# A change to a kernel

A Trainium2 kernel in Tile. Each change is traced through the code before it is run; then its result is given, and at the end why.

## The inputs

From the reference program:

~~~python
D_MODEL = 1024
BATCH = 1
SEQ = 512
DEPTH = 2
N_MIXERS = 2
N_A = (DEPTH + 1) // 2
N_B = DEPTH // 2
MLA_HEADS = 16
MLA_Q_RANK = 512
MLA_KV_RANK = 256
MLA_NOPE = 64
MLA_ROPE = 32
MLA_V = 64
MLA_IN = MLA_Q_RANK + MLA_KV_RANK + MLA_ROPE
DSA_HEADS = 16
DSA_KV_HEADS = 4
DSA_GROUP = DSA_HEADS // DSA_KV_HEADS
DSA_HEAD_DIM = 64
IDX_HEADS = 8
IDX_DIM = 64
TOPK_MAX = 256
DSA_IN = (DSA_HEADS * DSA_HEAD_DIM + 2 * DSA_KV_HEADS * DSA_HEAD_DIM
          + IDX_HEADS * IDX_DIM + IDX_DIM + IDX_HEADS)
MEM_LEN = 256
XA_HEADS = 4
XA_HEAD_DIM = D_MODEL // XA_HEADS
FFN_HIDDEN = -(-8 * D_MODEL // (3 * 256)) * 256
REL_BUCKETS = 32
REL_MAX_DIST = 128
Q_BLOCK = 128
ROPE_BASE = 10000.0
LN_EPS = 1e-5
RMS_EPS = 1e-6
ALPHA = (2 * DEPTH) ** 0.25
BETA = (8 * DEPTH) ** -0.25
kernel_name = "hybrid_mla_dsa_deepnorm_block"
gather_rows = jax.vmap(lambda table, idx: table[idx])
_drawn_inputs = setup_inputs
def setup_inputs(seed: int = 0) -> dict:
    key = jax.random.key(seed)
    ks = jax.random.split(key, 24)
    f32 = jnp.float32
    def w(k, shape, fan_in, scale=1.0):
        return jax.random.normal(k, shape, f32) * (fan_in ** -0.5) * scale
    x = jax.random.normal(ks[0], (BATCH, SEQ, D_MODEL), f32)
    mem = jax.random.normal(ks[1], (BATCH, MEM_LEN, D_MODEL), f32)
    offset = jax.random.randint(ks[2], (BATCH, 1), 0, 1024, dtype=jnp.int32)
    positions = (offset + jnp.arange(SEQ, dtype=jnp.int32)[None, :]).astype(jnp.int32)
    rel_bias = jax.random.normal(ks[3], (REL_BUCKETS, DSA_HEADS), f32) * 0.5
    return {
        "x": x,
        "mem": mem,
        "positions": positions,
        "rel_bias": rel_bias,
        "mla_w_in": w(ks[4], (N_A, D_MODEL, MLA_IN), D_MODEL),
        "mla_q_norm": 1.0 + 0.01 * jax.random.normal(ks[5], (N_A, MLA_Q_RANK), f32),
        "mla_w_uq": w(ks[6], (N_A, MLA_Q_RANK, MLA_HEADS * (MLA_NOPE + MLA_ROPE)), MLA_Q_RANK),
        "mla_kv_norm": 1.0 + 0.01 * jax.random.normal(ks[7], (N_A, MLA_KV_RANK), f32),
        "mla_w_ukv": w(ks[8], (N_A, MLA_KV_RANK, MLA_HEADS * (MLA_NOPE + MLA_V)), MLA_KV_RANK),
        "mla_w_o": w(ks[9], (N_A, MLA_HEADS * MLA_V, D_MODEL), MLA_HEADS * MLA_V, BETA),
        "dsa_w_in": w(ks[10], (N_B, D_MODEL, DSA_IN), D_MODEL),
        "dsa_w_o": w(ks[11], (N_B, DSA_HEADS * DSA_HEAD_DIM, D_MODEL), DSA_HEADS * DSA_HEAD_DIM, BETA),
        "xa_w_q": w(ks[12], (DEPTH, D_MODEL, D_MODEL), D_MODEL),
        "xa_w_kv": w(ks[13], (DEPTH, D_MODEL, 2 * D_MODEL), D_MODEL),
        "xa_w_o": w(ks[14], (DEPTH, D_MODEL, D_MODEL), D_MODEL, BETA),
        "ffn_w_in": w(ks[15], (DEPTH, D_MODEL, 2 * FFN_HIDDEN), D_MODEL),
        "ffn_w_down": w(ks[16], (DEPTH, FFN_HIDDEN, D_MODEL), FFN_HIDDEN, BETA),
        "ln_g": 1.0 + 0.01 * jax.random.normal(ks[17], (DEPTH, 3, D_MODEL), f32),
        "ln_b": 0.01 * jax.random.normal(ks[18], (DEPTH, 3, D_MODEL), f32),
    }
def setup_inputs(seed=0):
    import zlib
    import numpy as np
    out = dict(_drawn_inputs(seed))
    spreads = {}
    factors = {'mla_q_norm': 8.0, 'mla_kv_norm': 8.0}
    for name, (base, spread) in spreads.items():
        noise = np.random.default_rng([zlib.crc32(name.encode()), seed]).standard_normal(out[name].shape)
        drawn = base * np.exp(spread * noise) if base else spread * noise
        out[name] = __import__('jax').numpy.asarray(drawn.astype(out[name].dtype))
    for name, factor in factors.items():
        out[name] = (out[name] * factor).astype(out[name].dtype)
    return out
~~~

## The kernel

This version passes the check below. Parts that the changes do not touch are left out, as marked.

~~~python
import math
from contextlib import ExitStack
import numpy as np
import concourse.bass as bass
import concourse.tile as tile
from concourse import mybir
from concourse.masks import make_identity
from concourse._compat import with_exitstack
F32 = mybir.dt.float32
FR = mybir.dt.float32r
I32 = mybir.dt.int32
AF = mybir.ActivationFunctionType
ALU = mybir.AluOpType
AX = mybir.AxisListType
PSUM = bass.MemoryType.PSUM
DRAM = bass.MemoryType.DRAM
P = 128
S = 512
D = 1024
NT = S // P
NK = D // P
MEM = 256
FFN = 2816
NJ = FFN // P
FFN_GROUPS = ((0, 4), (4, 8), (8, 12), (12, 16), (16, 22))
NG = len(FFN_GROUPS) - 1
FS = FFN_GROUPS[NG][0] * P
ALPHA = 4.0 ** 0.25
LN_EPS = 1e-5
RMS_EPS = 1e-6
BIG = 2.0 ** 100
TOPK = 128
GW = 640
WARM = 8
INV_FREQ = [1.0, 0.5623413324356079, 0.3162277638912201, 0.17782793939113617,
# ... lines 36 to 38 left out
BUCKET_LO = [0, 1, 2, 3, 4, 5, 6, 7, 8, 9, 10, 11, 12, 13, 14, 15, 16, 19, 21, 24, 27, 31, 35, 40,
# ... lines 40 to 48 left out
    lo = np.array(BUCKET_LO, np.float32)
    hi = np.concatenate([lo[1:], [np.float32(3e38)]])
    lo[0] = -3e38
# ... lines 52 to 54 left out
    oh = ((d[None] >= lo[:, None]) & (d[None] < hi[:, None])).astype(np.float32)
    return c, oh
@with_exitstack
def tile_hybrid_mla_dsa_deepnorm_block(ctx: ExitStack, tc: tile.TileContext, A: dict, out: bass.AP):
    nc = tc.nc
    cp = ctx.enter_context(tc.tile_pool(name="cp", bufs=1))
    wp = ctx.enter_context(tc.tile_pool(name="wp", bufs=5))
    tp = ctx.enter_context(tc.tile_pool(name="tp", bufs=2))
    pp = ctx.enter_context(tc.tile_pool(name="pp", bufs=4, space=PSUM))
    dp = ctx.enter_context(tc.tile_pool(name="dp", bufs=1, space=DRAM))
    uid = [0]
    def nm(s):
        uid[0] += 1
        return f"{s}_{uid[0]}"
    def t2(dt=F32, shape=(P, 512)):
        return tp.tile(list(shape), dt, tag="t2", name=nm("t2"), bufs=37)
    def t8(dt=FR, shape=(P, 4, 512)):
        return tp.tile(list(shape), dt, tag="t8", name=nm("t8"), bufs=9)
    def small(n=1):
        return tp.tile([P, n], F32, tag="sm", name=nm("sm"), bufs=32)
    def bank(tag, shape=(P, 512)):
        return pp.tile(list(shape), F32, tag=tag, name=nm("ps"))
    def split(h, l, src, eng=None):
        nc.scalar.copy(h, src)
        (eng or nc.vector).tensor_tensor(l, src, h.bitcast(F32), op=ALU.subtract)
    def split_pe(h, l, ps):
        nc.scalar.copy(h, ps)
        nc.tensor.matmul(ps, identn, h, start=False, stop=True, skip_group_check=True)
        nc.scalar.copy(l, ps)
    def chunk(src, shape, eng=None):
        n = int(np.prod(shape[1:]))
        raw = wp.tile([P, 1024], F32, tag="raw", name=nm("raw"), bufs=4)
        nc.sync.dma_start(raw[:, :n], src)
        h = wp.tile([P, 1024], FR, tag="wh", name=nm("wh"))
        l = wp.tile([P, 1024], FR, tag="wl", name=nm("wl"))
        split(h[:, :n], l[:, :n], raw[:, :n], eng)
        if len(shape) == 2:
            return h[:, :n], l[:, :n]
        k = shape[1]
        return (h[:, :n].rearrange("p (k m) -> p k m", k=k), l[:, :n].rearrange("p (k m) -> p k m", k=k))
    def mm3(ps, st, mv, start, stop, more=False):
        nc.tensor.matmul(ps, st[0], mv[0], start=start, stop=False, skip_group_check=more)
        nc.tensor.matmul(ps, st[0], mv[1], start=False, stop=False, skip_group_check=more)
        nc.tensor.matmul(ps, st[1], mv[0], start=False, stop=stop, skip_group_check=more)
    ident = cp.tile([P, P], F32, name="ident")
    make_identity(nc, ident)
    warm = pp.tile([P, 512], F32, tag="b", name="warm")
    for _ in range(WARM):
        nc.tensor.matmul(warm[:, 0:P], ident, ident, start=True, stop=True)
    identr = cp.tile([P, P], FR, name="identr")
    nc.vector.tensor_copy(identr, ident)
    identn = cp.tile([P, P], FR, name="identn")
# ... lines 107 to 111 left out
    cst = cp.tile([P, 8], F32, name="cst")
    mhalf = cp.tile([P, 1], F32, name="mhalf")
    nc.gpsimd.memset(mhalf, -0.5)
    X = [None, None]
    def x_of(tt):
        return X[tt // 2][:, tt % 2]
    def load_x(src):
        for i in range(2):
            X[i] = t8(F32, (P, 2, D))
            nc.sync.dma_start(X[i], src[2 * P * i:2 * P * i + 2 * P, :].rearrange("(t p) d -> p t d", p=P))
    xsp = dp.tile([S, D], F32, name="xsp")
    scr = dp.tile([5, 16, P, GW], F32, name="scr")
    vscr = dp.tile([16, GW], F32, name="vscr")
    flag = cp.tile([1, 1], I32, name="flag")
    ones = cp.tile([P, 1], F32, name="ones")
    nc.gpsimd.memset(ones, 1.0)
    def hi_lo(src, rows, cols):
        res = []
        for op, arg in ((ALU.arith_shift_right, 16), (ALU.bitwise_and, 0xFFFF)):
            i_ = t2(I32)
            f_ = t2()
            nc.vector.tensor_scalar(i_[:rows, :cols], src, arg, None, op0=op)
            nc.vector.tensor_copy(f_[:rows, :cols], i_[:rows, :cols])
            res.append(f_)
        return res
    raw_x = [t8(F32) for _ in range(2)]
    raw_w = [wp.tile([P, 4, 256], F32, tag="raw", name=nm("raw"), bufs=4) for _ in range(2)]
    xr = A["xT"].rearrange("c p (k t) -> c p k t", k=2)
    wr = A["w_ckv"].rearrange("c p (k m) -> c p k m", k=4)
    for i in range(2):
        nc.sync.dma_start(raw_x[0][:, i], xr[0, :, i])
        nc.scalar.dma_start(raw_w[0][:, 2 * i:2 * i + 2], wr[0, :, 2 * i:2 * i + 2])
    nc.sync.dma_start(raw_x[0][:, 2:4], xr[1])
    nc.scalar.dma_start(raw_w[1], wr[1])
    nc.sync.dma_start(raw_x[1][:, 0:2], xr[2])
    nc.sync.dma_start(raw_x[1][:, 2:4], xr[3])
    NR, NC = 73, 7
    def general_bias():
        yield
        pn = t2(I32)
        for i in range(2):
# ... lines 153 to 170 left out
        with tc.If(r != 0):
            pk_, pq_ = t2(I32), tp.tile([P, NT], I32, tag="sm", name=nm("sm"), bufs=32)
# ... lines 173 to 216 left out
        for oh, (lo, hi) in zip(ohs, cols):
            nc.sync.dma_start(oh[0:32, 0:hi - lo], A["onehot"][:, lo:hi])
        yield
        for oh, (lo, hi) in zip(ohs, cols):
# ... lines 221 to 226 left out
    def bias_rows(h):
        dst = scr[0, h]
        nc.sync.dma_start(bass.AP(tensor=dst.tensor, offset=dst.offset, ap=[[GW + 1, P], [1, GW - 1]]),
                          vscr[h:h + 1, 0:GW - 1].broadcast_to((P, GW - 1)))
    def rstd_of(var, scale, eps):
        a = small()
        nc.gpsimd.tensor_scalar(a, var, scale, eps, op0=ALU.mult, op1=ALU.add)
        b = small()
        nc.gpsimd.tensor_tensor(b, a, mhalf, op=ALU.pow)
        return b
    def k_of(tiles, k):
        h, l = tiles[k // 4]
        return h[:, k % 4], l[:, k % 4]
    def load_ln(i, j):
        gb = t8(F32, (P, 2, D))
        nc.sync.dma_start(gb[:, 0], A["ln_g"][i, j:j + 1].broadcast_to((P, D)))
        nc.sync.dma_start(gb[:, 1], A["ln_b"][i, j:j + 1].broadcast_to((P, D)))
        return gb
    LASTS = (((0, 512), (512, 1024)), ((0, 704), (704, 1024)))
    TAIL = ((0, 256), (256, 512))
    class Norm:
        def __init__(self, gb, last=False, spill=False):
            self.gb, self.last, self.spill = gb, last, spill
            self.stats = {}
            self.XT = None if last else [(t8(), t8()) for _ in range(2)]
        def stat(self, tt, n, c0=0, c1=512):
            if tt not in self.stats:
                self.stats[tt] = small(24)
                self.ns = {**getattr(self, "ns", {}), tt: 0}
            i = self.ns[tt]
            self.ns[tt] += 1
            nc.vector.bn_stats(self.stats[tt][:, 6 * i:6 * i + 6], x_of(tt)[:, 512 * n + c0:512 * n + c1])
        def finish(self, tt):
# ... lines 260 to 288 left out
            if self.spill:
                nc.sync.dma_start(xsp[P * tt:P * tt + P, :], x_of(tt))
    def residual(ps, tt, n, first, c0=0, c1=512):
        x = x_of(tt)[:, 512 * n + c0:512 * n + c1]
        ps = ps[:, c0:c1]
        if first:
            nc.vector.scalar_tensor_tensor(x, x, ALPHA, ps, op0=ALU.mult, op1=ALU.add)
        else:
            nc.vector.tensor_tensor(x, x, ps, op=ALU.add)
    def out_proj(src, w, kc, norm, first):
        nk = 2 * kc
        for n in range(2):
            ws = [chunk(w(n, c), (P, 2, 512)) for c in range(kc)] if n else None
            if n == 0:
                ps = [bank("b") for _ in range(NT)]
                for c in range(kc):
                    wh, wl = chunk(w(n, c), (P, 2, 512))
                    for i in range(2):
                        k = 2 * c + i
                        sh, sl = src(k)
                        for tt in range(NT):
                            ts_ = slice(P * tt, P * tt + P)
                            mm3(ps[tt], (sh[:, ts_], sl[:, ts_]), (wh[:, i], wl[:, i]), k == 0, k == nk - 1)
                for tt in range(NT):
                    residual(ps[tt], tt, n, first)
                    if norm:
                        norm.stat(tt, n)
            else:
                for tt in range(NT):
                    ts_ = slice(P * tt, P * tt + P)
                    parts = TAIL if norm.last and tt == NT - 1 else ((0, 512),)
                    for c0, c1 in parts:
                        p1 = bank("b")
                        for k in range(nk):
                            sh, sl = src(k)
                            wh, wl = ws[k // 2]
                            mm3(p1[:, c0:c1], (sh[:, ts_], sl[:, ts_]), (wh[:, k % 2, c0:c1], wl[:, k % 2, c0:c1]), k == 0, k == nk - 1)
                        if tt and c0 == 0:
                            norm.finish(tt - 1)
                        residual(p1, tt, n, first, c0, c1)
                        norm.stat(tt, n, c0, c1)
                norm.finish(NT - 1)
    HALVES = ((0, 256), (256, 512))
    def proj(ps, w, XT, cols):
        for k in range(NK):
            xh, xl = k_of(XT, k)
            mm3(ps[:, cols[0]:cols[1]], (w[0][:, k], w[1][:, k]),
                (xh[:, cols[0]:cols[1]], xl[:, cols[0]:cols[1]]), k == 0, k == NK - 1)
    def proj_tiles(ws, XT, halves):
        pss = [bank("a") for _ in ws]
        if halves:
            for cols in HALVES:
                for ps, w in zip(pss, ws):
                    proj(ps, w, XT, cols)
        else:
            for ps, w in zip(pss, ws):
                proj(ps, w, XT, (0, 512))
        return pss
    class Softmax:
        def __init__(self, parts):
            self.parts = parts
            self.nb, self.sm = small(4), small(4)
        def exp(self, i, src, scale, in1=None):
            Sx, nb = self.parts[i], self.nb[:, i:i + 1]
            if in1 is not None:
                nc.vector.tensor_tensor_reduce(out=Sx, in0=src, in1=in1, op0=ALU.add, op1=ALU.min,
                                               scale=-scale, scalar=3e38, accum_out=nb)
                src, scale = Sx, -1.0
            else:
                nc.vector.tensor_reduce(nb, src, axis=AX.X, op=ALU.max)
                nc.vector.tensor_scalar(nb, nb, -scale, None, op0=ALU.mult)
            nc.scalar.activation(Sx, src, AF.Exp, bias=nb, scale=scale, accum_out=self.sm[:, i:i + 1])
        def bcast(self, dst):
            rc = small(4)
            nc.vector.reciprocal(rc, self.sm)
            nc.gpsimd.tensor_copy(dst, rc.unsqueeze(2).broadcast_to((P, 4, 64)))
            return self.parts
        def normalise(self):
            rc = small(4)
            nc.vector.reciprocal(rc, self.sm)
            for i, Sx in enumerate(self.parts):
                nc.vector.tensor_scalar(Sx, Sx, rc[:, i:i + 1], None, op0=ALU.mult)
            return self.parts
    def ts_of(tt):
        return slice(P * tt, P * tt + P)
    XT = [(t8(), t8()) for _ in range(2)]
# ... lines 375 to 377 left out
    def trig():
# ... lines 379 to 384 left out
        for _ in range(2):
# ... lines 386 to 390 left out
        MAGIC = 1.5 * 2.0 ** 23
# ... lines 392 to 410 left out
    TK, T0, T1 = t2(), t2(), t2()
# ... lines 412 to 414 left out
    for c in range(4):
        h, l = XT[c // 2]
        rx, rw = raw_x[c // 2], raw_w[c // 2]
        if c % 2 == 0:
            wh = wp.tile([P, 4, 256], FR, tag="wh", name=nm("wh"))
            wl = wp.tile([P, 4, 256], FR, tag="wl", name=nm("wl"))
        step = 1 if c == 0 else 2
# ... lines 422 to 443 left out
    steps = trig()
    def rms_t(ps, n, tt, g, dst):
        jk = t2()
        ss = small()
        nc.scalar.activation(jk[:, :n], ps[:, :n], AF.Square, accum_out=ss)
        rs = rstd_of(ss, 1.0 / n, RMS_EPS)
        cn = t2()
        nc.vector.scalar_tensor_tensor(cn[:, :n], ps[:, :n], rs, g, op0=ALU.mult, op1=ALU.mult)
        pt = bank("b", (P, 4, P))
        for k in range(n // P):
            nc.tensor.transpose(pt[:, k], cn[:, P * k:P * k + P], ident)
        ts_ = slice(P * tt, P * tt + P)
        split(dst[0][:, :, ts_], dst[1][:, :, ts_], pt[:, 0:n // P])
    MSC = 96.0 ** -0.5
    wts = {}
    V = {}
    OF = {}
# ... lines 461 to 469 left out
        ts_ = slice(P * kt, P * kt + P)
# ... lines 471 to 476 left out
        ps = bank("a")
# ... lines 478 to 506 left out
        pr, e = h // 2, h % 2
# ... lines 508 to 524 left out
        nc.vector.tensor_tensor(tq, pq, (T0, T1)[e], op=ALU.mult)
# ... lines 526 to 528 left out
    def mla_scores(h, q):
# ... lines 530 to 533 left out
        for qt in range(NT):
            n = P * (qt + 1)
            N = max(n, 256)
# ... lines 537 to 541 left out
    def mla_t(h, sx):
        pr, e = h // 2, h % 2
        if e == 0:
            OF[pr] = t2(), t2(F32, (P, 4, 2, 64))
        of, rb = OF[pr]
        Ss = sx.bcast(rb[:, :, e])
        PT = []
# ... lines 549 to 562 left out
        pr, e = h // 2, h % 2
        of, rb = OF[pr]
# ... lines 565 to 591 left out
    for h in range(16):
        PT = mla_t(h, Ss.pop(h))
# ... lines 594 to 600 left out
        if h == 0:
            next(table)
        else:
            bias_rows(h - 1)
    bias_rows(15)
    load_x(A["x"])
    def load_mem():
        m = []
        for c in range(2):
            raw = wp.tile([P, 4, 256], F32, tag="raw", name=nm("raw"), bufs=4)
            nc.sync.dma_start(raw, A["memT"][c])
            for i in range(2):
                h, l = t2(FR, (P, 2, 256)), t2(FR, (P, 2, 256))
                split(h, l, raw[:, 2 * i:2 * i + 2])
                m += [(h[:, 0], l[:, 0]), (h[:, 1], l[:, 1])]
        return m
    def xa_kv(i, hd, m):
        pk = bank("a", (P, 2, 256))
        for dt in range(2):
            wh, wl = chunk(A["xa_k"][i, 2 * hd + dt], (P, NK, P))
            for k in range(NK):
                mm3(pk[:, dt], (wh[:, k], wl[:, k]), m[k], k == 0, k == NK - 1)
        Kt = (t2(FR, (P, 2, 256)), t2(FR, (P, 2, 256)))
        split(Kt[0], Kt[1], pk)
        ws = [chunk(A["xa_v"][i, hd, c], (P, 4, 256)) for c in range(2)]
        pv = bank("a", (P, 2, 256))
        for mt in range(2):
            for k in range(NK):
                ms = slice(P * mt, P * mt + P)
                w = ws[k // 4]
                mm3(pv[:, mt], (m[k][0][:, ms], m[k][1][:, ms]), (w[0][:, k % 4], w[1][:, k % 4]), k == 0, k == NK - 1)
        Vt = (t2(FR, (P, 2, 256)), t2(FR, (P, 2, 256)))
        split(Vt[0], Vt[1], pv)
        return Kt, Vt
    def cross(i, XT, m, kv0):
        OT = []
        kvs = {0: kv0}
        def q_proj(hd):
            ws = [chunk(A["xa_q"][i, 2 * hd + dt], (P, NK, P)) for dt in range(2)]
            pq = proj_tiles(ws, XT, hd == 0)
            Q = []
            for dt in range(2):
                q = (t2(FR), t2(FR))
                split(q[0], q[1], pq[dt])
                Q.append(q)
            return Q
        def scores(hd, Q):
            Kt = kvs[hd][0]
            Sp = [t2(), t2()]
            sx = Softmax([Sp[qt // 2][:, 256 * (qt % 2):256 * (qt % 2) + 256] for qt in range(NT)])
            for qt in range(NT):
                ps = bank("b")
                ts_ = slice(P * qt, P * qt + P)
                for dt in range(2):
                    mm3(ps[:, 0:256], (Q[dt][0][:, ts_], Q[dt][1][:, ts_]), (Kt[0][:, dt], Kt[1][:, dt]), dt == 0, dt == 1)
                sx.exp(qt, ps[:, 0:256], 1.0 / 16.0)
            return sx
        def pv(hd, sx):
            Ss = sx.normalise()
            Vt = kvs[hd][1]
            PT = []
            for mb in range(2):
                pt = bank("a")
                for qt in range(NT):
                    nc.tensor.transpose(pt[:, P * qt:P * qt + P], Ss[qt][:, P * mb:P * mb + P], ident)
                p_ = (t2(FR), t2(FR))
                split(p_[0], p_[1], pt)
                PT.append(p_)
            for dt in range(2):
                po = bank("a")
                ds_ = slice(P * dt, P * dt + P)
                for mb in range(2):
                    mm3(po, (Vt[0][:, mb, ds_], Vt[1][:, mb, ds_]), PT[mb], mb == 0, mb == 1)
                o = (t2(FR), t2(FR))
                split(o[0], o[1], po)
                OT.append(o)
        Q = q_proj(0)
        for hd in range(4):
            Ss = scores(hd, Q)
            if hd < 3:
                Q = q_proj(hd + 1)
                kvs[hd + 1] = xa_kv(i, hd + 1, m)
            pv(hd, Ss)
        return OT
    def sp_operands(e, o):
        lo, hi = slice(0, 256), slice(256, 512)
        s12, s34 = t2(), t2()
        g = nc.gpsimd
        a11, oh, ol = t2(FR), t2(FR), t2(FR)
        split(a11[:, lo], a11[:, hi], e[:, lo])
        split(oh, ol, o)
        g.tensor_tensor(s12[:, lo], e[:, hi], o[:, hi], op=ALU.add)
        g.tensor_tensor(s12[:, hi], s12[:, lo], e[:, lo], op=ALU.subtract)
        g.tensor_tensor(s34[:, lo], e[:, lo], e[:, hi], op=ALU.subtract)
        g.tensor_tensor(s34[:, hi], o[:, lo], s12[:, hi], op=ALU.subtract)
        s12h, s12l, s34h, s34l = t2(FR), t2(FR), t2(FR), t2(FR)
        split(s12h, s12l, s12)
        split(s34h, s34l, s34)
        return {"A11": (a11[:, lo], a11[:, hi]), "A12": (oh[:, lo], ol[:, lo]), "A22": (oh[:, hi], ol[:, hi]),
                "S1": (s12h[:, lo], s12l[:, lo]), "S2": (s12h[:, hi], s12l[:, hi]),
                "S3": (s34h[:, lo], s34l[:, lo]), "S4": (s34h[:, hi], s34l[:, hi])}
    def sp_weights(src):
        r1, r2, r3 = t8(F32), t8(F32), t8(F32)
        nc.sync.dma_start(r1, src[:, 0:4])
        nc.sync.dma_start(r2, src[:, 4:8])
        def half(r, i):
            return r[:, 2 * i:2 * i + 2].rearrange("p a b -> p (a b)")
        B11, B12, B22, B21, T2, T3 = half(r1, 0), half(r1, 1), half(r2, 0), half(r2, 1), half(r3, 0), half(r3, 1)
        g = nc.gpsimd
        g.tensor_tensor(T3, B22, B12, op=ALU.subtract)
        g.tensor_tensor(B12, B12, B11, op=ALU.subtract)
        g.tensor_tensor(T2, B22, B12, op=ALU.subtract)
        return {"B11": B11, "T1": B12, "B22": B22, "B21": B21, "T2": T2, "T3": T3}
    def sp_steps(pairs, W, touched):
        c1, c2 = [bank("b"), bank("b")], [bank("b"), bank("b")]
        def radd(ps, tt, n):
            x = x_of(tt)[:, 512 * n:512 * n + 512]
            if (tt, n) in touched:
                nc.vector.tensor_tensor(x, x, ps, op=ALU.add)
            else:
                nc.vector.scalar_tensor_tensor(x, x, ALPHA, ps, op0=ALU.mult, op1=ALU.add)
                touched.add((tt, n))
        prods = (("A11", "B11", c1, True, (0, 0)), ("A12", "B21", c2, True, (0, 0)),
                 ("S2", "T2", c1, False, (0, 1)), ("S1", "T1", c2, True, (2, 1)),
                 ("S4", "B22", c2, False, (0, 1)), ("S3", "T3", c1, False, (2, 1)),
                 ("A22", "T4", c1, False, (2, 0)))
        for op, wn, ps, start, (t0, n) in prods:
            h = wp.tile([P, 1024], FR, tag="wh", name=nm("wh"))
            l = wp.tile([P, 1024], FR, tag="wl", name=nm("wl"))
            split(h, l, W[wn])
            if wn == "B21":
                nc.gpsimd.tensor_tensor(W["B21"], W["B21"], W["T2"], op=ALU.subtract)
                W["T4"] = W["B21"]
            yield
            for t in range(2):
                ts_ = slice(P * t, P * t + P)
                for i, pr in enumerate(pairs):
                    cs = slice(512 * i, 512 * i + 512)
                    mm3(ps[t], (pr[op][0][:, ts_], pr[op][1][:, ts_]), (h[:, cs], l[:, cs]),
                        start and i == 0, i == len(pairs) - 1, not start)
                radd(ps[t], t0 + t, n)
            yield
    def up_operands(XT):
        (b1h, b1l), (b2h, b2l) = XT
        lo, hi = slice(0, 256), slice(256, 512)
        ops = {"B11": [(b1h[:, k, lo], b1l[:, k, lo]) for k in range(4)],
               "B21": [(b2h[:, k, lo], b2l[:, k, lo]) for k in range(4)],
               "B22": [(b2h[:, k, hi], b2l[:, k, hi]) for k in range(4)],
               "T1": [], "T2": [], "T3": [], "T4": []}
        g = nc.gpsimd
        for kp in range(2):
            c1, c2 = slice(256 * kp, 256 * kp + 256), slice(512 + 256 * kp, 768 + 256 * kp)
            q = {n: t2(F32, (P, 2, 256)) for n in ("T1", "T2", "T3", "T4")}
            g.tensor_tensor(q["T1"], X[1][:, :, c1], X[0][:, :, c1], op=ALU.subtract)
            g.tensor_tensor(q["T3"], X[1][:, :, c2], X[1][:, :, c1], op=ALU.subtract)
            g.tensor_tensor(q["T2"], X[1][:, :, c2], q["T1"], op=ALU.subtract)
            g.tensor_tensor(q["T4"], X[0][:, :, c2], q["T2"], op=ALU.subtract)
            for n in ("T3", "T2", "T4", "T1"):
                pt = bank("b", (P, 2, 2, P))
                for k in range(2):
                    for tt in range(2):
                        nc.tensor.transpose(pt[:, k, tt], q[n][:, tt, P * k:P * k + P], ident)
                pt = pt.rearrange("p k t n -> p k (t n)")
                if n == "T1":
                    h, l = b1h[:, 2 * kp:2 * kp + 2, hi], b1l[:, 2 * kp:2 * kp + 2, hi]
                else:
                    h, l = t2(FR, (P, 2, 256)), t2(FR, (P, 2, 256))
                split(h, l, pt)
                ops[n] += [(h[:, k], l[:, k]) for k in range(2)]
        return ops
    def up_weights(src, W):
        r1, r2 = (wp.tile([P, 1024], F32, tag="raw", name=nm("raw"), bufs=4) for _ in range(2))
        lo, hi = slice(0, 512), slice(512, 1024)
        nc.sync.dma_start(r2, src[1])
        nc.sync.dma_start(r1, src[0])
        g = nc.gpsimd
        def km(a, c):
            return a[:, c].rearrange("p (k m) -> p k m", k=4)
        def both(r, names):
            h = wp.tile([P, 1024], FR, tag="wh", name=nm("wh"))
            l = wp.tile([P, 1024], FR, tag="wl", name=nm("wl"))
            split(h, l, r)
            for n, c in zip(names, (lo, hi)):
                W[n] = km(h, c), km(l, c)
        h, l = t2(FR), t2(FR)
        split(h, l, r2[:, hi])
        W["A22"] = km(h, lo), km(l, lo)
        g.tensor_tensor(r2[:, hi], r1[:, lo], r2[:, hi], op=ALU.add)
        g.tensor_tensor(r1[:, lo], r2[:, lo], r1[:, lo], op=ALU.subtract)
        yield
        both(r2, ("A11", "S1"))
        g.tensor_tensor(r2[:, lo], r2[:, hi], r2[:, lo], op=ALU.subtract)
        g.tensor_tensor(r2[:, hi], r1[:, hi], r2[:, lo], op=ALU.subtract)
        yield
        both(r2, ("S2", "S4"))
        yield
        both(r1, ("S3", "A12"))
        yield
    def up_block(W, prep, ops, steps):
        next(prep, None)
        pa, pc = bank("a"), bank("a")
        lo, hi = slice(0, 256), slice(256, 512)
        a, b, c = pa[:, lo], pc[:, hi], pc[:, lo]
        def prod(ps, w, x, start):
            for k in range(4):
                mm3(ps, (W[w][0][:, k], W[w][1][:, k]), ops[x][k], start and k == 0, k == 3, True)
        sg, t = t2(), t2()
        prod(a, "A11", "B11", True)
        nc.scalar.copy(sg[:, lo], a)
        prod(c, "S1", "T1", True)
        nc.scalar.copy(t[:, hi], c)
        next(steps, None)
        next(prep, None)
        prod(a, "S2", "T2", False)
        nc.scalar.copy(t[:, lo], a)
        prod(c, "S4", "B22", False)
        nc.vector.tensor_tensor(sg[:, hi], c, t[:, lo], op=ALU.add)
        next(steps, None)
        next(prep, None)
        prod(a, "S3", "T3", False)
        nc.vector.tensor_tensor(t[:, hi], a, t[:, hi], op=ALU.add)
        prod(b, "A12", "B21", True)
        nc.vector.tensor_tensor(sg[:, lo], b, sg[:, lo], op=ALU.add)
        next(steps, None)
        next(prep, None)
        nc.scalar.activation(sg, sg, AF.Silu)
        prod(a, "A22", "T4", False)
        nc.vector.tensor_tensor(sg[:, hi], t[:, hi], sg[:, hi], op=ALU.mult)
        nc.vector.tensor_tensor(sg[:, lo], a, sg[:, lo], op=ALU.mult)
        next(steps, None)
        return sg
    def ffn(i, XT, norm_of, between=None):
        touched = set()
        steps = iter(())
        def gate(pg, pu):
            sg = t2()
            nc.scalar.activation(sg, pg, AF.Silu)
            nc.vector.tensor_tensor(sg, pu, sg, op=ALU.mult)
            return sg
        def ahead(j):
            W = {}
            return W, up_weights(A["ffn_in"][i, j], W) if j < NJ else iter(())
        H = []
        for gi, (j0, j1) in enumerate(FFN_GROUPS):
            last = gi == len(FFN_GROUPS) - 1
            if between:
                next(between, None)
            pairs = []
            if not last:
                W = sp_weights(A["ffn_dg"][i, gi])
            for j in range(j0, j1, 2):
                if j == 0:
                    pss = proj_tiles([chunk(A["ffn_in"][i, jj, gu], (P, NK, P)) for jj in (j, j + 1) for gu in range(2)],
                                     XT, True)
                    W2, prep = ahead(2)
                    ops = up_operands(XT)
                    eo = [gate(pss[2 * jj], pss[2 * jj + 1]) for jj in range(2)]
                else:
                    eo = []
                    for jj in (j, j + 1):
                        now, (W2, prep) = (W2, prep), ahead(jj + 1)
                        for _ in now[1]:
                            pass
                        eo.append(up_block(now[0], prep, ops, steps))
                if last:
                    for sg in eo:
                        hh = (t2(FR), t2(FR))
                        split(hh[0], hh[1], sg)
                        H.append(hh)
                else:
                    pairs.append(sp_operands(*eo))
            if not last:
                steps = sp_steps(pairs, W, touched)
        norm = norm_of()
        out_proj(lambda k: H[k], lambda n, c: A["ffn_dl"][i, n, c], len(H) // 2, norm, False)
        return norm
    mem = load_mem()
    norm = Norm(load_ln(0, 0))
    out_proj(lambda k: OTs[k], lambda n, c: A["mla_o"][n, c], 4, norm, True)
    kv0 = xa_kv(0, 0, mem)
    OT = cross(0, norm.XT, mem, kv0)
    norm = Norm(load_ln(0, 1))
    out_proj(lambda k: OT[k], lambda n, c: A["xa_o"][0, n, c], 4, norm, True)
    norm = ffn(0, norm.XT, lambda: Norm(load_ln(0, 2), spill=True), general_bias())
    r = nc.values_load(flag[0:1, 0:1], engines=(mybir.EngineType.SP,), min_val=0, max_val=1)
    XT = norm.XT
    def stack_q(ps, QA, QB):
        nc.scalar.copy(QA[0:64], ps[0:64])
        nc.scalar.copy(QB[64:128], ps[64:128])
        nc.vector.tensor_tensor(QA[64:128], ps[0:64], QA[0:64].bitcast(F32), op=ALU.subtract)
        nc.vector.tensor_tensor(QB[0:64], ps[64:128], QB[64:128].bitcast(F32), op=ALU.subtract)
    def stack_q_pool(ps, QA, QB):
        f = t2()
        nc.scalar.copy(f, ps)
        nc.scalar.copy(QA[0:64], ps[0:64])
        nc.scalar.copy(QB[64:128], ps[64:128])
        nc.gpsimd.tensor_tensor(QA[64:128], f[0:64], QA[0:64].bitcast(F32), op=ALU.subtract)
        nc.gpsimd.tensor_tensor(QB[0:64], f[64:128], QB[64:128].bitcast(F32), op=ALU.subtract)
    wvs = [chunk(A["w_vi"][:, 264 * k0:264 * k1], (P, k1 - k0, 264)) for k0, k1 in ((0, 3), (3, 6), (6, 8))]
    VD = t8(FR, (P, 4, 4, P))
    wi = cp.tile([P, NT, 8], F32, name="wi")
    for tt in range(NT):
        pv = bank("a")
        ts_ = slice(P * tt, P * tt + P)
# ... lines 905 to 912 left out
    KIA, KIB = t2(FR), t2(FR)
# ... lines 914 to 942 left out
    MK = t8()
    nc.vector.tensor_copy(MK[:, 0, 0:256], mk0f[:, 0:256])
    masks[0] = MK[:, 0]
    def topk(qt, its):
        n = P * (qt + 1)
        acc = masks[qt]
        for it in its:
            m8 = tp.tile([P, 8], F32, tag="m8", name=nm("m8"), bufs=4)
            nc.vector.max(out=m8, in_=acc[:, :n])
            nc.vector.match_replace(out=acc[:, :n], in_to_replace=m8, in_values=acc[:, :n], imm_value=-3e38)
        if its[-1] < TOPK // 8 - 1:
            return
        mk = MK[:, qt]
        nc.vector.tensor_scalar(mk[:, :n], acc[:, :n], -2e38, -BIG, op0=ALU.is_gt, op1=ALU.mult)
        masks[qt] = mk
    todo = [(qt, [i]) for qt in range(1, NT) for i in range(TOPK // 8)]
    NTK, NTI = 5, 1
    KA, KB = [], []
    for j in range(2):
        for _ in range(2):
# ... lines 963 to 975 left out
    Q = []
    for j in range(8):
        for _ in range(min(NTK, len(todo))):
# ... lines 979 to 989 left out
    def dsa_scores(qt, g):
        n = P * (qt + 1)
        N = max(n, 256)
        ts_ = slice(P * qt, P * qt + P)
# ... lines 994 to 1005 left out
    def dsa_t(qt, g, sx):
        rb = t2(F32, (P, 4, 64))
        Ss = sx.bcast(rb)
        PT = []
# ... lines 1010 to 1020 left out
    def dsa_pv(qt, g, rb, PT):
        ts_ = slice(P * qt, P * qt + P)
# ... lines 1023 to 1028 left out
        OF = t2(F32, (P, 2, P))
# ... lines 1030 to 1041 left out
    LA = 12
    Ss, PT = {}, {}
    def run_s(i):
        if i < 16:
            Ss[i] = dsa_scores(*items[i])
    def run_t(i):
        PT[i] = dsa_t(*items[i], Ss.pop(i))
# ... lines 1049 to 1057 left out
        for _ in range(NTI):
# ... lines 1059 to 1065 left out
    OT = cross(1, norm.XT, mem, kv0)
# ... lines 1067 to 1069 left out
def _fm(w):
    k, m = w.shape
    return w.reshape(k // P, P, m // P, P).transpose(2, 1, 0, 3).reshape(m // P, P, k)
def _tm(w, kk, n):
    k, m = w.shape
    return w.reshape(k // (P * kk), kk, P, m // n, n).transpose(3, 0, 2, 1, 4).reshape(m // n, k // (P * kk), P, kk * n)
def _quarters(w):
    w = w.reshape(NG, 2, 2, P, 2, 512)
    q = [w[:, :, a, :, b].transpose(0, 2, 1, 3) for a, b in ((0, 0), (0, 1), (1, 1), (1, 0))]
    return np.concatenate(q, 2)
def layout(inputs):
    I = {k: np.asarray(v) for k, v in inputs.items()}
# ... lines 1082 to 1127 left out
def kernel(**inputs):
# ... lines 1129 to 1133 left out
    A = {k: nc.dram_tensor(f"in_{k}_dram", v.shape, mybir.dt.from_np(v.dtype), kind="ExternalInput").ap()
         for k, v in f.items()}
    out = nc.dram_tensor("out_0_dram", (S, D), F32, kind="ExternalOutput").ap()
# ... lines 1137 to 1141 left out
~~~

## The check

Each version is built for the chip and then run in the instruction-level simulator with its race detector on. The run must end, and the outputs must be finite and agree with the reference within bounds. A version can fail by a data race, a semaphore race, a deadlock, NaN or inf, wrong values, a read of memory that it has not written, or a refusal by the build. The simulator fills memory that was never written with NaN and refuses most reads of bytes that still belong to an earlier tile. Tile gives a tile its slot at its first write; tiles of one tag take their slots in the order in which the code first writes them, while other ready work may be reordered; a deadlock over slots is found when the kernel is built.

## Change 1, to the kernel above

~~~diff
--- before.py
+++ after.py
@@ -682,23 +682,33 @@
                 kvs[hd + 1] = xa_kv(i, hd + 1, m)
             pv(hd, Ss)
         return OT
-    def sp_operands(e, o):
+    def sp_operands(e, o, ops):
         lo, hi = slice(0, 256), slice(256, 512)
-        s12, s34 = t2(), t2()
         g = nc.gpsimd
         a11, oh, ol = t2(FR), t2(FR), t2(FR)
         split(a11[:, lo], a11[:, hi], e[:, lo])
         split(oh, ol, o)
+        ops.update(A11=(a11[:, lo], a11[:, hi]), A12=(oh[:, lo], ol[:, lo]), A22=(oh[:, hi], ol[:, hi]))
+        yield
+        s12, s34 = t2(), t2()
         g.tensor_tensor(s12[:, lo], e[:, hi], o[:, hi], op=ALU.add)
         g.tensor_tensor(s12[:, hi], s12[:, lo], e[:, lo], op=ALU.subtract)
         g.tensor_tensor(s34[:, lo], e[:, lo], e[:, hi], op=ALU.subtract)
         g.tensor_tensor(s34[:, hi], o[:, lo], s12[:, hi], op=ALU.subtract)
+        yield
         s12h, s12l, s34h, s34l = t2(FR), t2(FR), t2(FR), t2(FR)
         split(s12h, s12l, s12)
         split(s34h, s34l, s34)
-        return {"A11": (a11[:, lo], a11[:, hi]), "A12": (oh[:, lo], ol[:, lo]), "A22": (oh[:, hi], ol[:, hi]),
-                "S1": (s12h[:, lo], s12l[:, lo]), "S2": (s12h[:, hi], s12l[:, hi]),
-                "S3": (s34h[:, lo], s34l[:, lo]), "S4": (s34h[:, hi], s34l[:, hi])}
+        ops.update(S1=(s12h[:, lo], s12l[:, lo]), S2=(s12h[:, hi], s12l[:, hi]),
+                   S3=(s34h[:, lo], s34l[:, lo]), S4=(s34h[:, hi], s34l[:, hi]))
+        yield
+    def h_operands(sgs):
+        for sg in sgs:
+            hh = (t2(FR), t2(FR))
+            split(hh[0], hh[1], sg)
+            H_of[0].append(hh)
+        yield
+    H_of = [None]
     def sp_weights(src):
         r1, r2, r3 = t8(F32), t8(F32), t8(F32)
         nc.sync.dma_start(r1, src[:, 0:4])
@@ -706,13 +716,19 @@
         def half(r, i):
             return r[:, 2 * i:2 * i + 2].rearrange("p a b -> p (a b)")
         B11, B12, B22, B21, T2, T3 = half(r1, 0), half(r1, 1), half(r2, 0), half(r2, 1), half(r3, 0), half(r3, 1)
-        g = nc.gpsimd
-        g.tensor_tensor(T3, B22, B12, op=ALU.subtract)
-        g.tensor_tensor(B12, B12, B11, op=ALU.subtract)
-        g.tensor_tensor(T2, B22, B12, op=ALU.subtract)
-        return {"B11": B11, "T1": B12, "B22": B22, "B21": B21, "T2": T2, "T3": T3}
+        def sums():
+            g = nc.gpsimd
+            g.tensor_tensor(T3, B22, B12, op=ALU.subtract)
+            yield
+            g.tensor_tensor(B12, B12, B11, op=ALU.subtract)
+            yield
+            g.tensor_tensor(T2, B22, B12, op=ALU.subtract)
+            yield
+            g.tensor_tensor(B21, B21, T2, op=ALU.subtract)
+            yield
+        return {"B11": B11, "T1": B12, "B22": B22, "B21": B21, "T2": T2, "T3": T3, "T4": B21}, sums()
     def sp_steps(pairs, W, touched):
-        c1, c2 = [bank("b"), bank("b")], [bank("b"), bank("b")]
+        cs_ = {}
         def radd(ps, tt, n):
             x = x_of(tt)[:, 512 * n:512 * n + 512]
             if (tt, n) in touched:
@@ -720,26 +736,29 @@
             else:
                 nc.vector.scalar_tensor_tensor(x, x, ALPHA, ps, op0=ALU.mult, op1=ALU.add)
                 touched.add((tt, n))
-        prods = (("A11", "B11", c1, True, (0, 0)), ("A12", "B21", c2, True, (0, 0)),
-                 ("S2", "T2", c1, False, (0, 1)), ("S1", "T1", c2, True, (2, 1)),
-                 ("S4", "B22", c2, False, (0, 1)), ("S3", "T3", c1, False, (2, 1)),
-                 ("A22", "T4", c1, False, (2, 0)))
-        for op, wn, ps, start, (t0, n) in prods:
-            h = wp.tile([P, 1024], FR, tag="wh", name=nm("wh"))
-            l = wp.tile([P, 1024], FR, tag="wl", name=nm("wl"))
-            split(h, l, W[wn])
-            if wn == "B21":
-                nc.gpsimd.tensor_tensor(W["B21"], W["B21"], W["T2"], op=ALU.subtract)
-                W["T4"] = W["B21"]
-            yield
-            for t in range(2):
-                ts_ = slice(P * t, P * t + P)
-                for i, pr in enumerate(pairs):
-                    cs = slice(512 * i, 512 * i + 512)
-                    mm3(ps[t], (pr[op][0][:, ts_], pr[op][1][:, ts_]), (h[:, cs], l[:, cs]),
-                        start and i == 0, i == len(pairs) - 1, not start)
-                radd(ps[t], t0 + t, n)
-            yield
+        def step(op, wn, c, start, t0, n):
+            hl = []
+            def weights():
+                h = wp.tile([P, 1024], FR, tag="wh", name=nm("wh"))
+                l = wp.tile([P, 1024], FR, tag="wl", name=nm("wl"))
+                split(h, l, W[wn])
+                hl.append((h, l))
+            def product():
+                if not cs_:
+                    cs_.update({q: [bank("b"), bank("b")] for q in (1, 2)})
+                h, l = hl[0]
+                for t in range(2):
+                    ts_ = slice(P * t, P * t + P)
+                    for i, pr in enumerate(pairs):
+                        cs = slice(512 * i, 512 * i + 512)
+                        mm3(cs_[c][t], (pr[op][0][:, ts_], pr[op][1][:, ts_]), (h[:, cs], l[:, cs]),
+                            start and i == 0, i == len(pairs) - 1, not start)
+                    radd(cs_[c][t], t0 + t, n)
+            return weights, product
+        return [step(*a) for a in (("A11", "B11", 1, True, 0, 0), ("A12", "B21", 2, True, 0, 0),
+                                   ("S2", "T2", 1, False, 0, 1), ("S1", "T1", 2, True, 2, 1),
+                                   ("S4", "B22", 2, False, 0, 1), ("S3", "T3", 1, False, 2, 1),
+                                   ("A22", "T4", 1, False, 2, 0))]
     def up_operands(XT):
         (b1h, b1l), (b2h, b2l) = XT
         lo, hi = slice(0, 256), slice(256, 512)
@@ -768,11 +787,14 @@
                 split(h, l, pt)
                 ops[n] += [(h[:, k], l[:, k]) for k in range(2)]
         return ops
-    def up_weights(src, W):
+    def up_loads(src):
         r1, r2 = (wp.tile([P, 1024], F32, tag="raw", name=nm("raw"), bufs=4) for _ in range(2))
-        lo, hi = slice(0, 512), slice(512, 1024)
         nc.sync.dma_start(r2, src[1])
         nc.sync.dma_start(r1, src[0])
+        return r1, r2
+    def up_weights(raws, W):
+        r1, r2 = raws
+        lo, hi = slice(0, 512), slice(512, 1024)
         g = nc.gpsimd
         def km(a, c):
             return a[:, c].rearrange("p (k m) -> p k m", k=4)
@@ -789,6 +811,7 @@
         g.tensor_tensor(r1[:, lo], r2[:, lo], r1[:, lo], op=ALU.subtract)
         yield
         both(r2, ("A11", "S1"))
+        yield
         g.tensor_tensor(r2[:, lo], r2[:, hi], r2[:, lo], op=ALU.subtract)
         g.tensor_tensor(r2[:, hi], r1[:, hi], r2[:, lo], op=ALU.subtract)
         yield
@@ -796,42 +819,10 @@
         yield
         both(r1, ("S3", "A12"))
         yield
-    def up_block(W, prep, ops, steps):
-        next(prep, None)
-        pa, pc = bank("a"), bank("a")
+    def ffn(i, XT, norm_of, between=iter(())):
+        touched = set()
+        H_of[0] = []
         lo, hi = slice(0, 256), slice(256, 512)
-        a, b, c = pa[:, lo], pc[:, hi], pc[:, lo]
-        def prod(ps, w, x, start):
-            for k in range(4):
-                mm3(ps, (W[w][0][:, k], W[w][1][:, k]), ops[x][k], start and k == 0, k == 3, True)
-        sg, t = t2(), t2()
-        prod(a, "A11", "B11", True)
-        nc.scalar.copy(sg[:, lo], a)
-        prod(c, "S1", "T1", True)
-        nc.scalar.copy(t[:, hi], c)
-        next(steps, None)
-        next(prep, None)
-        prod(a, "S2", "T2", False)
-        nc.scalar.copy(t[:, lo], a)
-        prod(c, "S4", "B22", False)
-        nc.vector.tensor_tensor(sg[:, hi], c, t[:, lo], op=ALU.add)
-        next(steps, None)
-        next(prep, None)
-        prod(a, "S3", "T3", False)
-        nc.vector.tensor_tensor(t[:, hi], a, t[:, hi], op=ALU.add)
-        prod(b, "A12", "B21", True)
-        nc.vector.tensor_tensor(sg[:, lo], b, sg[:, lo], op=ALU.add)
-        next(steps, None)
-        next(prep, None)
-        nc.scalar.activation(sg, sg, AF.Silu)
-        prod(a, "A22", "T4", False)
-        nc.vector.tensor_tensor(sg[:, hi], t[:, hi], sg[:, hi], op=ALU.mult)
-        nc.vector.tensor_tensor(sg[:, lo], a, sg[:, lo], op=ALU.mult)
-        next(steps, None)
-        return sg
-    def ffn(i, XT, norm_of, between=None):
-        touched = set()
-        steps = iter(())
         def gate(pg, pu):
             sg = t2()
             nc.scalar.activation(sg, pg, AF.Silu)
@@ -839,38 +830,95 @@
             return sg
         def ahead(j):
             W = {}
-            return W, up_weights(A["ffn_in"][i, j], W) if j < NJ else iter(())
-        H = []
-        for gi, (j0, j1) in enumerate(FFN_GROUPS):
-            last = gi == len(FFN_GROUPS) - 1
-            if between:
+            return (W, up_weights(raws.pop(j), W)) if j < NJ else (W, iter(()))
+        raws = {}
+        next(between, None)
+        pss = proj_tiles([chunk(A["ffn_in"][i, jj, gu], (P, NK, P)) for jj in (0, 1) for gu in range(2)], XT, True)
+        for j in (2, 3):
+            raws[j] = up_loads(A["ffn_in"][i, j])
+        ops = up_operands(XT)
+        eo = [gate(pss[2 * jj], pss[2 * jj + 1]) for jj in range(2)]
+        W, prep = ahead(2)
+        for _ in prep:
+            pass
+        group = {j0: gi for gi, (j0, j1) in enumerate(FFN_GROUPS)}
+        queue, ready, pairs, post, sums = [], [], [], iter(()), iter(())
+        pairs = [{}]
+        post = sp_operands(*eo, pairs[0])
+        Wd, dsums = sp_weights(A["ffn_dg"][i, 0])
+        eo = []
+        ordered = ExitStack()
+        ordered.enter_context(tc.manual_schedule(engines={mybir.EngineType.PE, mybir.EngineType.DVE,
+                                                          mybir.EngineType.Activation, mybir.EngineType.Pool}))
+        def weights():
+            if queue:
+                w, p = queue.pop(0)
+                w()
+                ready.append(p)
+        def product():
+            if ready:
+                ready.pop(0)()
+        for j in range(2, NJ):
+            first = False
+            if j in group:
+                gi, first = group[j], True
                 next(between, None)
-            pairs = []
-            if not last:
-                W = sp_weights(A["ffn_dg"][i, gi])
-            for j in range(j0, j1, 2):
-                if j == 0:
-                    pss = proj_tiles([chunk(A["ffn_in"][i, jj, gu], (P, NK, P)) for jj in (j, j + 1) for gu in range(2)],
-                                     XT, True)
-                    W2, prep = ahead(2)
-                    ops = up_operands(XT)
-                    eo = [gate(pss[2 * jj], pss[2 * jj + 1]) for jj in range(2)]
-                else:
-                    eo = []
-                    for jj in (j, j + 1):
-                        now, (W2, prep) = (W2, prep), ahead(jj + 1)
-                        for _ in now[1]:
-                            pass
-                        eo.append(up_block(now[0], prep, ops, steps))
-                if last:
-                    for sg in eo:
-                        hh = (t2(FR), t2(FR))
-                        split(hh[0], hh[1], sg)
-                        H.append(hh)
-                else:
-                    pairs.append(sp_operands(*eo))
-            if not last:
-                steps = sp_steps(pairs, W, touched)
+                queue += sp_steps(pairs, Wd, touched)
+                sums, pairs = dsums, []
+            if j + 2 < NJ:
+                raws[j + 2] = up_loads(A["ffn_in"][i, j + 2])
+            Wn, prep = ahead(j + 1)
+            pa, pc = bank("a"), bank("a")
+            a, b, c = pa[:, lo], pc[:, hi], pc[:, lo]
+            def prod(ps, w, x, start):
+                for k in range(4):
+                    mm3(ps, (W[w][0][:, k], W[w][1][:, k]), ops[x][k], start and k == 0, k == 3, True)
+            sg, t = t2(), t2()
+            next(prep, None)
+            next(sums, None)
+            if first and gi < NG:
+                Wd, dsums = sp_weights(A["ffn_dg"][i, gi])
+            prod(a, "A11", "B11", True)
+            nc.scalar.copy(sg[:, lo], a)
+            weights()
+            prod(c, "S1", "T1", True)
+            nc.scalar.copy(t[:, hi], c)
+            next(prep, None)
+            prod(a, "S2", "T2", False)
+            nc.scalar.copy(t[:, lo], a)
+            prod(c, "S4", "B22", False)
+            nc.vector.tensor_tensor(sg[:, hi], c, t[:, lo], op=ALU.add)
+            next(prep, None)
+            weights()
+            next(post, None)
+            product()
+            next(post, None)
+            if first:
+                next(sums, None)
+                next(sums, None)
+            prod(a, "S3", "T3", False)
+            nc.vector.tensor_tensor(t[:, hi], a, t[:, hi], op=ALU.add)
+            prod(b, "A12", "B21", True)
+            nc.vector.tensor_tensor(sg[:, lo], b, sg[:, lo], op=ALU.add)
+            next(prep, None)
+            nc.scalar.activation(sg, sg, AF.Silu)
+            prod(a, "A22", "T4", False)
+            nc.vector.tensor_tensor(sg[:, hi], t[:, hi], sg[:, hi], op=ALU.mult)
+            nc.vector.tensor_tensor(sg[:, lo], a, sg[:, lo], op=ALU.mult)
+            next(post, None)
+            product()
+            next(prep, None)
+            eo.append(sg)
+            W = Wn
+            if j >= FFN_GROUPS[NG][0]:
+                post, eo = h_operands(eo), []
+            elif j % 2:
+                pairs.append({})
+                post, eo = sp_operands(*eo, pairs[-1]), []
+        for _ in post:
+            pass
+        ordered.close()
+        H = H_of[0]
         norm = norm_of()
         out_proj(lambda k: H[k], lambda n, c: A["ffn_dl"][i, n, c], len(H) // 2, norm, False)
         return norm
~~~

### Trace

1. Hunks in order.
- `sp_operands` becomes a three-stage generator that fills a dict; tag t2. The new `h_operands` appends to `H_of[0]`.
- `sp_weights` returns the dict and a generator `sums()`. The in-place `B21 - T2` moves here, and `"T4": B21` is in the dict from the start; tag t8.
- `sp_steps` returns seven (weights, product) pairs. The four "b" banks are allocated at the first product; tags wh, wl.
- `up_loads` is split off `up_weights` (tag raw, bufs 4), which gains one yield, five in all.
- `up_block` is removed and `ffn` becomes one loop j = 2..21 under `tc.manual_schedule`, with loads two blocks ahead; tags raw, a, b, wh, wl, t2, t8.

2. Schedule of queue, ready and sums. `group` = {0:0, 4:1, 8:2, 12:3, 16:4}, NG = 4. At j=2 and 3 the queue is empty and `sums` is `iter(())`. At j=4: `queue += sp_steps(pairs, Wd, touched)`, `sums = dsums`. `next(sums, None)` at the top of each trip runs once, plus twice more when `first`.
- j=4, top: sum 1, T3 = B22 − B12.
- `weights()` splits B11 (step 1). The second `weights()` splits B21 (step 2). `product()` runs step 1.
- `if first`: sum 2 (B12 −= B11, giving T1) and sum 3 (T2 = B22 − T1). The last `product()` runs step 2.
- j=5, top: sum 4, B21 −= T2. Then weights T2, T1 and products 3, 4.
- j=6: B22, T3. j=7: T4 and product 7. The second `weights()` and `product()` find empty lists.

3. Does the A12·B21 split see B21 already overwritten by T4? `split(h, l, W[wn])` for B21 is traced at j=4 and `g.tensor_tensor(B21, B21, T2, ...)` at j=5, so the read precedes the write, and Tile tracks the write-after-read. T4 is split at j=7, after sum 4. T3 is formed before B12 changes. T2 and T1 are split at j=5, after sums 2 and 3. The values match the old `prods` table.

4. Rebinding. `Wd, dsums = sp_weights(...)` at j=4 comes after `sp_steps` captured the old dict and `sums` took the old generator. `sums, pairs = dsums, []` rebinds the name, and the closure keeps the old list of two dicts. At j=16, gi=4, `gi < NG` is false, so no load goes out of range. The steps of group 3 run at j=16..19.

5. Who fills the operand dicts before the first read? `pairs[0]` has its three stages run by the three `next(post, None)` of j=2. After j=3, `sp_operands(*eo, pairs[-1])` is created and runs in j=4: stage 1 (A11, A12, A22) before the first `product()`, which needs A11; stage 3 before the second, which needs A12. S-operands are first read at j=5. After j=5 and j=7 the next list gets two dicts, and `eo` holds two tiles each time. From j=16, `h_operands(eo)` takes one tile per trip; the final `for _ in post` drains j=21, so H has 6 entries and kc = 3.

6. `prep`: five `next(prep, None)` per trip against five yields, so `Wn` is complete at the end of trip j. `raws.pop(j)` finds 2 and 3 from the prologue; trip j loads j+2 and pops j+1, and j=19 loads 21. `between` is advanced once before and at j=4, 8, 12, 16: five times, as before.

7. Tag t8, bufs 9. Live in the FFN: X (2), XT (4), Wd (3) = 9. At j=4 the new r1, r2 loads need slots held by group 0's r1, r2, r3 until j=5 to 7, as with the old code. Old r1 (B11, T1) is freed at j=5, old r3 (T2, T3) at j=6, old r2 at j=7. The new r3 is first written by sum 1 at j=8. Compute engines do not wait on these loads before j=8.

8. The SP queue is the open question. In trace order it holds, at j=4, raw[6] loads, then the blocked r1, r2 loads, then raw[7] at j=5. New r1 gets a slot after the T1 split at j=5, which needs raw[6] only. New r2 needs the second slot, freed by the T3 split, the second `weights()` of j=6. Ahead of it on ScalarE at j=6 is `next(prep, None)`, `split(h, l, r2[:, hi])` of raw[7]. If raw[7] sat behind new r2 on SP, this would be a cycle. SP is absent from `engines={PE, DVE, Activation, Pool}`, the loads carry tags t8 and raw, and ready work of another tag may be reordered. raw[7] needs slots freed by block 5's preparation at j=4, so it is ready first. The engine list closes this, provided the previous `Norm`'s gb and the earlier tiles have been released, which happens before j=2.

9. Tag raw, bufs 4. The prologue has four `chunk` raws, then raw[2], raw[3]; each chunk raw is freed by its split. Trip j=2 loads raw[4] into raw[2]'s slots, freed by the prologue drain. Trip j holds raw[j+1] and raw[j+2]: 4 tiles, which fits.

10. Tags wh, wl, bufs 5, with fixed engine order. Entering j=5, W holds three (A11/S1, S2/S4, S3/A12). First `weights()`: 4. After `prod(c, "S1")` the first is freed: 3. `both(r2, ("A11","S1"))`: 4. After S2 and S4: 3. Second `weights()`: 4. `product()` frees one: 3. After S3 and A12: 2. `both(S2,S4)`: 3. `product()`: 2. `both(S3,A12)`: 3. The peak is 4 of 5, and every release is traced before the allocation that needs it. The prologue's four chunks are freed by `proj_tiles`.

11. Tag t2, bufs 37. Persistent: `ops` T2, T3, T4 at 2 × 2 each = 12. In j=4: old pair 0 (7), A22 of W (2) and Wn (2), e and o (2), sg and t (2), stage 1 (3) = 30. Then s12, s34 give 32 and free e, o: 30. t and W's A22 are freed: 27. Stage 3 adds 4: 31, and a11 tiles drop after step 1. At j=6: old pairs keep oh, ol and s34 (4 each, s12 freed at j=5) = 8; 12 + 8 + 4 + 2 + 2 + 3 + 2 = 33 at peak. At j=8 both pairs give 32 as at j=4. All are below 37. The tiles of `general_bias` are left out and cannot be counted.

12. PSUM. Tag b: four banks first written at j=4, released after step 7 at j=7 (c1) and step 5 at j=6 (c2); the next group's are first written at j=8. Tag a: two per trip out of four. `prod(b, "A12", "B21", True)` clears bank pc's bits after c's last accumulation. The Trainium skill, "PSUM — Partial Sum Buffer", states that this clears bits, not data, so the order is safe and unchanged. Any "b" bank use inside `general_bias` is left out; at j=4, 8, 12 it precedes the first product, with the earlier banks' readers already traced.

13. Legality: GpSimd operands are all SBUF tiles. The Trainium skill does not say what `tc.manual_schedule` accepts.

14. Weighing. No value error, unwritten read or certain slot cycle follows from the printed lines. The riskiest new access is the r2 load of `sp_weights` waiting for a t8 slot ahead of raw[7]; the `engines=` set that leaves SP reorderable closes it. Next come the t2 count with `general_bias` (33 plus unseen tiles against 37) and the builder's acceptance of `manual_schedule`. The forecast is a pass, with deadlock as the main residual risk.

Verdict before the run: it passes the check (chance of passing: 66 in 100).

### Result

The version passed the check.

## Why change 1 passed

A near version deadlocked:

~~~text
DeadlockException: Deadlock detected!
Tile t8_1093_5103 (needed by I-5106, InstDMACopy from kernel.py::715) is waiting for a slot of tag 't8' of pool 'tp' (bufs=9); all of that tag's slots are held by t8_1052_4832, t8_1053_4833, t8_1092_5102, t8_656_2520, t8_657_2522, t8_934_4126, t8_935_4127, t8_936_4128, t8_937_4129.
Tile raw_1095_5107 (needed by I-5110, InstDMACopy from kernel.py::793) is waiting for a slot of tag 'raw' of pool 'wp' (bufs=3); all of that tag's slots are held by raw_1078_4981, raw_1079_4982, raw_1096_5108.
If the tiles on a line above must be live at the same time, raise bufs= for their tag or give some of them another tag.
[cut]
~~~

From that version to this one (the hunks that bear on the fault; 6 others are left out):

~~~diff
--- before.py
+++ after.py
@@ -789,5 +789,5 @@
         return ops
     def up_loads(src):
-        r1, r2 = (wp.tile([P, 1024], F32, tag="raw", name=nm("raw"), bufs=3) for _ in range(2))
+        r1, r2 = (wp.tile([P, 1024], F32, tag="raw", name=nm("raw"), bufs=4) for _ in range(2))
         nc.sync.dma_start(r2, src[1])
         nc.sync.dma_start(r1, src[0])
@@ -862,10 +863,7 @@
             if j in group:
                 gi, first = group[j], True
-                if between:
-                    next(between, None)
+                next(between, None)
                 queue += sp_steps(pairs, Wd, touched)
                 sums, pairs = dsums, []
-                if gi < NG:
-                    Wd, dsums = sp_weights(A["ffn_dg"][i, gi])
             if j + 2 < NJ:
                 raws[j + 2] = up_loads(A["ffn_in"][i, j + 2])
@@ -879,4 +877,6 @@
             next(prep, None)
             next(sums, None)
+            if first and gi < NG:
+                Wd, dsums = sp_weights(A["ffn_dg"][i, gi])
             prod(a, "A11", "B11", True)
             nc.scalar.copy(sg[:, lo], a)
~~~

The tight place is tag t8, bufs=9. X (2), XT (4) and the current `sp_weights` tiles r1, r2 hold 8 slots. r3 gets its slot only at its first write, `g.tensor_tensor(T3, B22, B12, op=ALU.subtract)`, which `next(sums, None)` traces at j=4. The deciding rule is the check's, not a skill page's: tiles of one tag are first written in code order.

Here `next(sums, None)` stands before `Wd, dsums = sp_weights(...)`. The old r3 takes the ninth slot, and the new loads wait for the T1 split (j=5) and the T3 split (j=6).

The near version called `sp_weights` ahead of that line. Counting `nm` calls through j=2 and 3 makes t8_1052 and t8_1053 the old r1, r2, and t8_1092, t8_1093 the new ones. t8_1092 took the ninth slot and t8_1093 waited. The old r3 is absent from the holders and had to come after t8_1093. The T3 write itself reads B12 in the old r1 and B22 in the old r2, so neither frees before it.

The raw line is likely a consequence: raw_1078 and raw_1079 await GpSimd work behind the same write. `bufs=3` alone is not run. That deadlock gave no program; a chip run of this version is not run.

The trace in hindsight. The trace closed a neighbouring risk, not the one the near run shows. Steps 7 and 8 decided it. Step 7's 9 slots hold only because sum 1 writes the old r3 before the new loads are traced; step 2 puts sum 1 at the top of j=4, but no step sets it against the new loads. Steps 8 and 14 rested on a guess that SP, absent from `engines=`, may be reordered; the build found no cycle there.

Step 11 is false in code order: "s12, s34 give 32". The first `product()` precedes stage 2 and frees both a11 tiles, so the count is 30, and after stage 3 it is 29, not 31. The 32 given for j=8 is 30 for the same reason; the peak of 33 at j=6 stands.

Steps 11 and 12 rested on the left-out `general_bias`. The pass settles t2 and `manual_schedule` for the build.

To carry over. When a change defers a tile's first write into a generator and its tag has no spare slot, list that tag's first writes in code order. Check that the deferred write comes before the next group's loads, since those loads wait on tiles whose release depends on it.
